# A change to a kernel

A Trainium2 kernel in raw Bass. Each change is traced through the code before it is run; then its result is given, and at the end why.

## The inputs

From the reference program:

~~~python
D_MODEL = 2048
BATCH = 1
SEQ = 512
DEPTH = 1
GRID_W = 64
HEAD_DIM = 128
MIX_WIDTH = D_MODEL
NA_WIDTH = MIX_WIDTH // 2
DA_WIDTH = MIX_WIDTH - NA_WIDTH
NA_HEADS = NA_WIDTH // HEAD_DIM
DA_HEADS = DA_WIDTH // HEAD_DIM
DA_QK_DIM = HEAD_DIM // 2
NA_WIN_ROWS_MAX = 8
NA_WIN_COLS = 16
T5_BUCKETS = 32
T5_MAX_DIST = 128
D_FF = -(-8 * D_MODEL // (3 * 256)) * 256
Q_BLOCK = 128
EPS = 1e-6
PROJ_WIDTH = 3 * NA_WIDTH + 2 * DA_HEADS * 2 * DA_QK_DIM + DA_WIDTH
kernel_name = "hybrid_na_diffattn_adaln_block"
_drawn_inputs = setup_inputs
def setup_inputs(seed: int = 0) -> dict:
    key = jax.random.key(seed)
    ks = jax.random.split(key, 20)
    f32 = jnp.float32
    D = D_MODEL
    nrm = lambda k, shape, s: jax.random.normal(k, shape, f32) * s
    return {
        "x": nrm(ks[0], (BATCH, SEQ, D), 1.0),
        "c": nrm(ks[1], (BATCH, D), 1.0),
        "w_ada": nrm(ks[2], (DEPTH, D, 6 * D), 0.5 * D ** -0.5),
        "b_ada": nrm(ks[3], (DEPTH, 6 * D), 0.01),
        "norm1_g": 1.0 + nrm(ks[4], (DEPTH, D), 0.02),
        "w_in": nrm(ks[5], (DEPTH, D, PROJ_WIDTH), D ** -0.5),
        "na_rpb": nrm(ks[6], (DEPTH, NA_HEADS, 2 * NA_WIN_ROWS_MAX - 1, 2 * NA_WIN_COLS - 1), 0.5),
        "na_out_g": 1.0 + nrm(ks[7], (DEPTH, NA_WIDTH), 0.02),
        "da_lambda": nrm(ks[8], (DEPTH, 4, DA_QK_DIM), 0.1),
        "da_subln_g": 1.0 + nrm(ks[9], (DEPTH, HEAD_DIM), 0.02),
        "t5_table": nrm(ks[10], (T5_BUCKETS, DA_HEADS), 0.5),
        "w_out": nrm(ks[11], (DEPTH, MIX_WIDTH, D), MIX_WIDTH ** -0.5),
        "norm2_g": 1.0 + nrm(ks[12], (DEPTH, D), 0.02),
        "w_gate": nrm(ks[13], (DEPTH, D, D_FF), D ** -0.5),
        "w_up": nrm(ks[14], (DEPTH, D, D_FF), D ** -0.5),
        "w_down": nrm(ks[15], (DEPTH, D_FF, D), D_FF ** -0.5),
        "final_g": 1.0 + nrm(ks[16], (D,), 0.02),
    }
def setup_inputs(seed=0):
    import zlib
    import numpy as np
    out = dict(_drawn_inputs(seed))
    spreads = {}
    factors = {'b_ada': 3.978,
     'norm1_g': 8.0,
     'na_out_g': 8.0,
     'da_lambda': 5.745,
     'da_subln_g': 8.0,
     't5_table': 2.825,
     'norm2_g': 8.0,
     'final_g': 2.906}
    for name, (base, spread) in spreads.items():
        noise = np.random.default_rng([zlib.crc32(name.encode()), seed]).standard_normal(out[name].shape)
        drawn = base * np.exp(spread * noise) if base else spread * noise
        out[name] = __import__('jax').numpy.asarray(drawn.astype(out[name].dtype))
    for name, factor in factors.items():
        out[name] = (out[name] * factor).astype(out[name].dtype)
    return out
~~~

## The kernel

This version passes the check below. Parts that the changes do not touch are left out, as marked.

~~~python
import math
from contextlib import ExitStack
import numpy as np
import concourse.bass as bass
from concourse import mybir
from concourse.alu_op_type import AluOpType as ALU
F32 = mybir.dt.float32
F32R = mybir.dt.float32r
ACT = mybir.ActivationFunctionType
AX = mybir.AxisListType
P = 128
D = 2048
S = 512
KT = D // P
QB = S // P
NH = 16
NAH = 8
GW = 64
WIN = 16
RR, RC = 15, 31
FF = 5632
FT = FF // P
CH = 4
FC = FT // CH
HALF = KT // 2
PW = HALF * P
DK = (6, 5)
EPS = 1e-6
LAM_INIT = 0.8 - 0.6 * math.exp(-0.3 * 0)
BIG = 1e30
LAG = 1
BW = 2 * (NAH - 1) * GW
RAW_A, RAW_B = 6, 4
FIRST = 2
KA, KB = 8, 5
NK = KA + KB
HEAD0 = KT + 2 * KB
WO0 = 6 * NH
assert HEAD0 + 4 * NK == 6 * NK
AO = 8
ADA = {"na4": (6, -6), "da4": (2, 48 - 2 * (NAH + 1)), "da6": (8, 56 - 8 * NK)}
ADA_O = 72
MIX_POOL = 12
MLP0 = WO0 + 2 * KT
CP = 4 * FC + 2 * KT
PAD = 64
def bucket_starts():
    n = np.arange(S)
    large = 8 + np.floor(2 * np.log2(np.maximum(n, 1) / 8) + 1e-9).astype(int)
    b = np.where(n < 8, n, np.minimum(large, 15))
    return [int(np.argmax(b == t)) for t in range(16)] + [S]
def layer(nc, x, c, w_ada, b_ada, norm1_g, w_first, w_in, rpb, na_g, lam_p, sub_g, t5, w_out, norm2_g, w_gu, w_down,
          final_g, out):
    ctx = ExitStack()
    with ctx:
        def sb(name, cols, dt=F32, parts=P):
            return ctx.enter_context(nc.sbuf_tensor(name, [parts, cols], dt))
        def sem(name):
            return ctx.enter_context(nc.semaphore(name))
        def bank(name):
            return ctx.enter_context(nc.psum_tensor(name, [P, S], F32))
        H_hi = sb("H_hi", KT * S, F32R)
        H_lo = sb("H_lo", KT * S, F32R)
        x_at = (nc.sbuf_base + 31) // 32 * 32
        X = sb("X", KT * S)
# ... lines 66 to 71 left out
        sq = sb("sq", 2 * S)
        sqacc = sb("sqacc", S)
        root = sb("root", S)
        rstd = sb("rstd", S)
        ones = sb("ones", P)
# ... lines 77 to 81 left out
        gn1, gn2, gfin = sb("gn1", KT), sb("gn2", KT), sb("gfin", KT)
# ... lines 83 to 89 left out
        LINE = 128
# ... lines 91 to 104 left out
        PT = [[split_att[:, S * (2 * i + w):S * (2 * i + w + 1)] for w in range(2)] for i in range(2)]
# ... lines 106 to 115 left out
        rpb_d = nc.dram_tensor("rpb_d", [2 * PAD + NAH * RR * RC], F32, kind="Internal")
        t5_d = nc.dram_tensor("t5_d", [NAH, 1024], F32, kind="Internal")
        keys_d = nc.dram_tensor("keys_d", [NK, P, S], F32, kind="Internal")
# ... lines 119 to 121 left out
        Ob = bank("O")
        Mb = bank("M")
# ... lines 124 to 148 left out
        last_sq, last_added, diag_made, rstd_spread = sem("last_sq"), sem("last_added"), sem("diag_made"), sem("rstd_spread")
        q_high, k_high, v_high, t_high = sem("q_high"), sem("k_high"), sem("v_high"), sem("t_high")
        q_out, k_out, v_out = sem("q_out"), sem("k_out"), sem("v_out")
        scored, biased, exped = sem("scored"), sem("biased"), sem("exped")
        inv_made, lam_part, probs = sem("inv_made"), sem("lam_part"), sem("probs")
        turned, turned_out = sem("turned"), sem("turned_out")
        v_turned, v_ready = sem("v_turned"), sem("v_ready")
        weighed, o_out = sem("weighed"), sem("o_out")
        o_sq, o_sum, o_log, o_rstd = sem("o_sq"), sem("o_sum"), sem("o_log"), sem("o_rstd")
        bias_in, bias_ok, bias_step = sem("bias_in"), sem("bias_ok"), sem("bias_step")
        acc_zero = sem("acc_zero")
        pool_sq, sq_added = sem("pool_sq"), sem("sq_added")
        na_scaled = sem("na_scaled")
        mix_hi, mix_ready, mix_ready_p = sem("mix_hi"), sem("mix_ready"), sem("mix_ready_p")
        x_new = sem("x_new")
        t_made, h2_hi = sem("t_made"), sem("h2_hi")
        mlp_ready = sem("mlp_ready")
        gated, f_made, f_hi = sem("gated"), sem("f_made"), sem("f_hi")
        dve_passed, pool_passed = sem("dve_passed"), sem("pool_passed")
        y_made, y_out = sem("y_made"), sem("y_out")
        def blocks(ap):
            return ap.rearrange("p (q t) -> p q t", t=P)
        def w_parts(slot):
            if slot < 2:
                return W_hi[:, slot * PW:slot * PW + PW], W_lo[:, slot * PW:slot * PW + PW]
            return W2_hi[:, :], W2_lo[:, :]
        def landings(slot, group):
            return 16 * group + 16 * (3, 3, 4, 4, 1 - NK, 1 - NK)[slot]
        SUM_PE = (5, 7, 9, 11, 13, 15)
        SUM_DVE = tuple(k for k in range(KT) if k not in SUM_PE)
        KEY_SLOTS = (0, 1, 4, 5)
        LATE_SLOTS = (2, 3, 0, 1)
        def piece_no(p, w, each):
            return 4 * p + (HEAD0 + w) if each == 4 else 6 * p + w
        def pieces_of(p):
            return 4 if p < NK else 6
        PAIR1 = [(b, k) for k in range(HALF) for b in range(2)]
        PAIR2 = [(0, k) for k in range(HALF, HALF + LAG)]
        for k in range(HALF + LAG, KT - 1):
            PAIR2 += [(0, k), (1, k - LAG)]
        PAIR2 += [(1, k) for k in range(KT - 1 - LAG, KT - 1)] + [(0, KT - 1), (1, KT - 1)]
        PAIR_SRC = (0, 2, 1, 3)
        def wait_before(eng, passed, what, value):
            eng.wait_ge(what, value)
            if not isinstance(value, int):
                eng.sem_inc(passed, 1)
        def backwards(ap):
            return blocks(ap)[:, :, ::-1]
        def ada_of(p, form):
            each, u0 = ADA[form]
            return each * p + u0, each
        def q_scale(kind):
            return float(P) ** -0.5 if kind == "na" else float(P // 2) ** -0.5
        def score_no(a, kind):
            return 4 * a if kind == "na" else 8 * a - 4 * NAH
        block = ctx.enter_context(nc.Block())
        @block.sync
        def _(sp):
            def load(slot, src, cols):
                sp.dma_start(raw[:, slot * PW:slot * PW + cols], src).then_inc(raw_in[slot], 16)
            def load_head(p, w, each):
                piece = w + 2 * (each == 4 and w >= 2)
                if isinstance(p, int) and p < FIRST:
                    half, c0 = piece % 2, (3 * p + piece // 2) * P
                    sp.dma_start(blocks(raw[:, w * PW:w * PW + PW]),
                                 w_first[HALF * half:HALF * half + HALF, :, c0:c0 + P].rearrange("k p c -> p k c"))\
                        .then_inc(raw_in[w], 16)
                    return
                load(w, w_in[bass.ds(6 * p + (piece - 6 * FIRST), 1)].rearrange("a p n -> (a p) n"), PW)
            def load_key(p):
                sp.dma_start(key_land, keys_d.ap()[bass.ds(p, 1)].rearrange("a p n -> (a p) n")).then_inc(key_in, 16)
            def load_ada(half, u):
                sp.dma_start(adar[:, half * 1024:half * 1024 + 1024],
                             w_ada[bass.ds(64 + u, 1)].rearrange("a p n -> (a p) n")).then_inc(ada_in[half], 16)
            def load_mod(i):
                if i >= 4:
                    sp.wait_ge(mod_dot, i - 3)
                row = 2 * KT * (1 - i // KT) + 2 * (i % KT)
                sp.dma_start(mod_rows[i % 4].rearrange("p (j c) -> p j c", j=2),
                             w_ada[row:row + 2].rearrange("j p c -> p j c")).then_inc(mod_in[i % 4], 16)
            def load_keys(k):
                if k >= 4:
                    sp.wait_ge(lo_done, k - 3)
                r0 = KEY_SLOTS[k % 4] * PW
                sp.dma_start(blocks(raw[:, r0:r0 + 2 * P]),
                             w_first[k].rearrange("p (h w c) -> p h w c", h=2, w=3)[:, :, 1, :]).then_inc(keys_in[k % 4], 16)
                c0 = (k % HALF) * P
                rows = w_in[0:6 * (KA - FIRST)].rearrange("(h w) p c -> p h w c", w=6)
                sp.dma_start(blocks(raw[:, r0 + 2 * P:r0 + KA * P]), rows[:, :, 2 + k // HALF, c0:c0 + P])\
                    .then_inc(keys_in[k % 4], 16)
            def load_late(i):
                slot = LATE_SLOTS[i % 4]
                if i in (2, 3):
                    sp.wait_ge(lo_done, KT - 4 + i - 1)
                elif i >= 4:
                    sp.wait_ge(lo_done, KT + i - 3)
                load(slot, w_in[6 * (KA - FIRST + i // 2) + 2 + i % 2], PW)
# ... lines 246 to 264 left out
            def next_head(p, each, v, loads):
                if v < loads:
                    if loads > each and v >= each:
                        sp.wait_ge(k_out, p + 1)
                    else:
                        sp.wait_ge(lo_done, piece_no(p, v, each) + 1)
                    load_head(p + 1, v, loads)
            for w in range(4):
                next_head(0, 4, w, 4)
            for s in range(4):
                sp.wait_ge(key_stored[s], 16 * len(range(s, NK, 4)))
            sp.wait_ge(k_out, 1)
            load_key(1)
            def head_loads(p, form, each, loads):
                u, dots = ada_of(p, form)
                for v in range(max(dots, loads)):
                    next_head(p, each, v, loads)
                    if v == 3 and loads == 4:
                        sp.wait_ge(k_out, p + 1)
                        load_key(p + 1)
                    if v >= dots:
                        continue
                    if not isinstance(p, int) or u + v >= 2:
                        sp.wait_ge(ada_dot, u + (v - 1))
                    load_ada(v % 2, u + v)
# ... lines 290 to 303 left out
            def load_out_ada(i, v):
                sp.dma_start(first[v], w_ada[bass.ds(AO * i + (64 + ADA_O - AO + v), 1)].rearrange("a p n -> (a p) n"))\
                    .then_inc(first_in[v], 16)
# ... lines 307 to 318 left out
                sp.wait_ge(lo_done, MLP0 - 4 + j + 1)
                load(j, w_gu[PAIR_SRC[j]], PW)
            def mlp_loads(cc, f0):
                n0 = CP * cc + MLP0
                with sp.Fori(f0, FC) as f:
                    for j in range(4):
                        sp.wait_ge(lo_done, n0 + 4 * f + (j - 3))
                        load(j, w_gu[bass.ds(cc * (4 * FC) + 4 * f + j, 1)].rearrange("a p n -> (a p) n"), PW)
                with sp.Fori(0, KT // 2) as m:
                    for j in range(4):
                        sp.wait_ge(lo_done, n0 + 4 * m + (4 * FC + j - 3))
                        src = w_down[bass.ds(cc * KT + 2 * m + j // 2, 1)].rearrange("a p n -> (a p) n")
                        k0 = DK[0] * P * (j % 2)
                        load(j, src[:, k0:k0 + DK[j % 2] * P], DK[j % 2] * P)
            mlp_loads(0, 1)
            with sp.Fori(1, CH) as cc:
                mlp_loads(cc, 0)
            for g in range(KT // 2):
                sp.wait_ge(y_made, 2 * g + 2)
                sp.dma_start(out[:, 2 * g * S:2 * (g + 1) * S], X[:, 2 * g * S:2 * (g + 1) * S]).then_inc(y_out, 16)
            sp.wait_ge(y_out, 16 * KT // 2)
        @block.tensor
        def _(pe):
            def tile(bank, w, j, src_hi, src_lo, k, start, stop):
                wh, wl = w[0][:, j * P:j * P + P], w[1][:, j * P:j * P + P]
                xh, xl = src_hi[:, k * S:k * S + S], src_lo[:, k * S:k * S + S]
                pe.matmul(bank[:, :], wh, xh, start=start, stop=False)
                pe.matmul(bank[:, :], wh, xl, start=False, stop=False)
                return pe.matmul(bank[:, :], wl, xh, start=False, stop=stop)
            def piece(n, slot, bank, src_hi, src_lo, kts, last_k, between=()):
                pe.wait_ge(lo_done, n + 1)
                for j, k in enumerate(kts):
                    if j in between:
                        between[j]()
                    mm = tile(bank, w_parts(slot), j, src_hi, src_lo, k, k == 0, k == last_k)
                mm.then_inc(used, 1)
            def pair(n, banks, ready, between1=(), between2=()):
                for order, slots, n1, between in ((PAIR1, (0, 2), n, between1), (PAIR2, (1, 2), n + 2, between2)):
                    seen = set()
                    for i, (b, k) in enumerate(order):
# ... lines 359 to 366 left out
                        if k % HALF == HALF - 1:
                            mm.then_inc(used, 1)
            def half_kts(h):
                return range(HALF * h, HALF * h + HALF)
            def scores(a, kind, q):
# ... lines 372 to 377 left out
                for m in range(maps):
# ... lines 379 to 384 left out
                    pe.matmul(Sb[t % 2][:, :], qh[r, cols], kl[r, :], start=False, stop=False)
                    pe.matmul(Sb[t % 2][:, :], ql[r, cols], kh[r, :], start=False, stop=True).then_inc(scored, 1)
            def turn_v(a, kind):
                pe.wait_ge(v_out, a + 1)
                if kind == "da" and not (isinstance(a, int) and a == NAH):
                    pe.wait_ge(o_log, a - NAH)
                for k in range(QB):
                    tr = pe.transpose(Mb[:, k * P:k * P + P], vT[:, k * P:k * P + P], ident[:, :])
                tr.then_inc(v_turned, 1)
            def turn_probs(a, k):
                if k == 0:
                    pe.wait_ge(probs, 4 * a + 4)
                if k >= 2 or not isinstance(a, int) or a > 0:
                    pe.wait_ge(turned_out, 4 * a + (k - 1))
                for q in range(QB):
                    tr = pe.transpose(Tb[k % 2][:, q * P:q * P + P], E0[q][:, k * P:k * P + P], ident[:, :])
                tr.then_inc(turned, 1)
            def weigh(a, k):
                if k == 0:
                    pe.wait_ge(v_ready, a + 1)
                    if not isinstance(a, int) or a > 0:
                        pe.wait_ge(o_out, a)
                pe.wait_ge(turned_out, 4 * a + (k + 1))
                hi, lo = PT[k % 2]
                cols = slice(k * P, k * P + P)
                pe.matmul(Ob[:, :], V_hi[:, cols], hi, start=(k == 0), stop=False)
                pe.matmul(Ob[:, :], V_hi[:, cols], lo, start=False, stop=False)
                pe.matmul(Ob[:, :], V_lo[:, cols], hi, start=False, stop=(k == QB - 1)).then_inc(weighed, 1)
            def head_sum(a):
                pe.wait_ge(o_sq, a - (NAH - 1))
                pe.matmul(Mb[:, :], ones[:, :], sq[:, 0:S], start=True, stop=True).then_inc(o_sum, 1)
            def all_sum(n_added):
                pe.wait_ge(sq_added, n_added)
                pe.matmul(Mb[:, :], ones[:, :], sqacc[:, :], start=True, stop=True).then_inc(stat_made, 1)
            def head_piece(p, w, each, between=()):
                piece(piece_no(p, w, each), w % 2, Pb[(w // 2) % 2], H_hi, H_lo, half_kts(w % 2), KT - 1, between)
            def col_sum(n):
                pe.wait_ge(last_added, n)
                for q in range(QB):
                    mm = pe.matmul(Mb[:, q:q + 1], sqacc[:, q * P:q * P + P], ones[:, 0:1], start=True, stop=True)
                mm.then_inc(stat_made, 1)
                for q in range(QB):
                    pe.wait_ge(diag_made, 4 * n + (q - 3))
                    mm = pe.matmul(Mb[:, q * P:q * P + P], ones[:, :], sq[:, S + q * P:S + q * P + P], start=True, stop=True)
                mm.then_inc(rstd_spread, 1)
            def at_mid(f, *args):
                return {HALF // 2: lambda: f(*args)}
            def na_step4(p, a):
                scores(a, "na", 0)
                head_piece(p, 0, 4, {2: lambda: scores(a, "na", 1), 5: lambda: scores(a, "na", 2)})
                head_piece(p, 1, 4, {0: lambda: scores(a, "na", 3), 3: lambda: turn_v(a, "na")})
                pe.wait_ge(v_out, p)
                head_piece(p, 2, 4, {0: lambda: turn_probs(a, 0), 2: lambda: turn_probs(a, 1),
                                     4: lambda: (weigh(a, 0), turn_probs(a, 2)),
                                     7: lambda: (weigh(a, 1), turn_probs(a, 3))})
                pe.wait_ge(q_out, p + 1)
                head_piece(p, 3, 4, {2: lambda: weigh(a, 2), 5: lambda: weigh(a, 3)})
            def da_step4(p, a, prev):
                scores(a, "da", 0)
                head_piece(p, 0, 4, {2: lambda: head_sum(a - 1) if prev else None, 4: lambda: scores(a, "da", 1)})
                head_piece(p, 1, 4, {1: lambda: scores(a, "da", 2), 6: lambda: turn_v(a, "da")})
                pe.wait_ge(v_out, p)
                head_piece(p, 2, 4, {0: lambda: scores(a, "da", 3)})
                pe.wait_ge(q_out, p + 1)
                head_piece(p, 3, 4, {0: lambda: turn_probs(a, 0), 1: lambda: turn_probs(a, 1),
                                     3: lambda: (weigh(a, 0), turn_probs(a, 2)),
                                     5: lambda: (weigh(a, 1), turn_probs(a, 3)), 7: lambda: weigh(a, 2)})
                weigh(a, 3)
# ... lines 453 to 484 left out
            for k in SUM_PE:
                pe.wait_ge(sq_made, k + 1)
                pe.matmul(Mb[:, :], ones[:, :], sq1[k % 4], start=(k == SUM_PE[0]), stop=False).then_inc(sq_summed, 1)
            pe.wait_ge(sq_folded, len(SUM_DVE) - 1)
            pe.matmul(Mb[:, :], ones[:, :], rstd[:, :], start=False, stop=True).then_inc(sq_summed, 1)
            pe.wait_ge(id_ready, 2)
            pe.wait_ge(cs_ready, D // S)
            pe.wait_ge(log_made, 1)
            for k in range(KT):
                pe.wait_ge(lo_done, k + 1)
                pe.wait_ge(h_ready, k + 1)
                for b in range(KA):
                    mm = tile(key_banks[b], w_parts(k % 2), b, H_hi, H_lo, k, k == 0, k == KT - 1)
                mm.then_inc(used, 1)
            for j in range(KB):
                pe.wait_ge(key_out, j + 1 if j < 2 else KA + j - 1)
# ... lines 501 to 503 left out
            for h in range(2):
                head_piece(0, h, 4, {j: lambda k=k: pe.wait_ge(h_shifted, k + 1) for j, k in enumerate(half_kts(h))})
            pe.wait_ge(key_out, NK)
            head_piece(0, 2, 4)
# ... lines 508 to 519 left out
            def mix_tile(k):
                pe.wait_ge(mix_ready_p, k + 1) if k < MIX_POOL else pe.wait_ge(mix_ready, k - MIX_POOL + 1)
# ... lines 522 to 537 left out
            def gate_up(n0, f):
                for g in range(2):
                    yield g
                    for h in range(2):
                        piece(n0 + 4 * f + (2 * g + h), h, Pb[g], H_hi, H_lo, half_kts(h), KT - 1)
            def chunk(cc, peel):
                n0 = CP * cc + MLP0
                f0 = 0
                if peel:
                    pair(n0, Pb, lambda k: pe.wait_ge(mlp_ready, k + 1))
                    f0 = 1
                with pe.Fori(f0, FC) as f:
                    for g in gate_up(n0, f):
                        pe.wait_ge(f_made if g else gated, cc * FC + f)
                with pe.Fori(0, KT // 2) as i:
                    for b in range(2):
                        m = 2 * i + b
                        pe.wait_ge(x_new, cc * KT + m + (KT - 1))
                        for h in range(2):
                            pe.wait_ge(mlp_ready, cc * FC + (KT + (DK[0] if h == 0 else FC)))
                            piece(n0 + 2 * m + (4 * FC + h), h, Tb[b], F_hi, F_lo,
                                  range(DK[0] * h, DK[0] * h + DK[h]), FC - 1)
            chunk(0, True)
            with pe.Fori(1, CH) as cc:
                chunk(cc, False)
            col_sum(2)
        @block.scalar
        def _(act):
            def split(n, slot, raw_slot, count, cols=PW, slot_free=2):
                act.wait_ge(raw_in[raw_slot], count)
                if slot_free:
                    act.wait_ge(used, n + (1 - slot_free))
                act.activation(w_parts(slot)[0][:, 0:cols], raw[:, raw_slot * PW:raw_slot * PW + cols],
                               ACT.Copy).then_inc(hi_done, 1)
            def split_head(p, w, each):
                split(piece_no(p, w, each), w % 2, w, landings(w, p))
            def exp(a, kind, q):
                maps = 1 if kind == "na" else 2
                for m in range(maps):
                    t = q * maps + m
                    act.wait_ge(biased, score_no(a, kind) + (t + 1))
                    e = E0[q] if m == 0 else E1[q % 2]
                    act.activation(e, e, ACT.Exp, bias=nmax[:, t:t + 1], scale=-1.0, accum_out=rs[:, t:t + 1])\
                        .then_inc(exped, 1)
            def take_out(p, w, each, bank, dst, what, scale):
                act.wait_ge(used, piece_no(p, w, each) + 1)
                act.activation(dst, blocks(bank[:, :]) if w == 1 else bank[:, :], ACT.Copy, scale=scale).then_inc(what, 1)
            def take_turned(a, k):
                act.wait_ge(turned, 4 * a + (k + 1))
                if k >= 2 or not isinstance(a, int) or a > 0:
                    act.wait_ge(weighed, 4 * a + (k - 1))
                act.activation(PT[k % 2][0], Tb[k % 2][:, :], ACT.Copy).then_inc(t_high, 1)
            def take_v_high(a):
                act.wait_ge(v_turned, a + 1)
                act.activation(V_hi, Mb[:, :], ACT.Copy).then_inc(v_high, 1)
            def o_square(a):
                act.wait_ge(weighed, 4 * a + 4)
                act.activation(sq[:, 0:S], Ob[:, :], ACT.Square).then_inc(o_sq, 1)
            def inverse_root(width, log_sem, n, done):
                act.activation(root[:, :], Mb[:, :], ACT.Ln, bias=eps[:, 0:1], scale=1.0 / width).then_inc(log_sem, 1)
                act.wait_ge(log_sem, n)
                act.activation(rstd[:, :], root[:, :], ACT.Exp, scale=-0.5).then_inc(done, 1)
            def o_rooted(a):
                act.wait_ge(o_sum, a - (NAH - 1))
                inverse_root(P, o_log, a - (NAH - 1), o_rstd)
            def all_root(n, width):
                act.wait_ge(stat_made, n - 1) if n > 1 else act.wait_ge(sq_summed, len(SUM_PE) + 1)
                inverse_root(width, log_made, n, root_made)
            def col_root(n):
                act.activation(root_warm[:, :], eps[:, :], ACT.Sqrt)
                act.wait_ge(x_new, KT if n == 3 else KT * (CH + 1))
                act.activation(sq[:, 0:S], X[:, (KT - 1) * S:], ACT.Square).then_inc(last_sq, 1)
                if n == 3:
                    split_out(KT // 2, 2, 1, 3)
                act.wait_ge(stat_made, n - 1)
                act.activation(rs[:, 0:QB], Mb[:, 0:QB], ACT.Sqrt, bias=eps[:, 0:1], scale=1.0 / D).then_inc(root_made, 1)
            def take_key(p):
                act.wait_ge(key_in, 16 * p + 16)
                act.activation(k_hi, key_land, ACT.Copy).then_inc(k_high, 1)
            def na_step4(p, pkind, a):
                split_head(p, 1, 4)
# ... lines 619 to 689 left out
            def mix_high(k):
                act.activation(H_hi[:, k * S:k * S + S], X[:, k * S:k * S + S], ACT.Copy).then_inc(mix_hi, 1)
            for dst, src in ((bT, b_ada), (gn1, norm1_g), (gsub, sub_g), (gn2, norm2_g), (gfin, final_g), (gna, na_g)):
                act.dma_start(dst[:, :], src).then_inc(par_in, 16)
            act.dma_start(lams[:, :], lam_p.partition_broadcast(P)).then_inc(par_in, 16)
            def square(k):
                act.wait_ge(x_in[k // 2], 16)
                if k - 4 in SUM_PE:
                    act.wait_ge(sq_summed, SUM_PE.index(k - 4) + 1)
                elif k >= 4:
                    act.wait_ge(sq_folded, max(1, SUM_DVE.index(k - 4)))
                act.activation(sq1[k % 4], X[:, k * S:k * S + S], ACT.Square).then_inc(sq_made, 1)
            for k in range(KT):
# ... lines 703 to 709 left out
            for k in range(KT):
# ... lines 711 to 713 left out
                r0 = KEY_SLOTS[k % 4] * PW
                act.activation(w_parts(k % 2)[0], raw[:, r0:r0 + PW], ACT.Copy).then_inc(hi_done, 1)
                act.wait_ge(xn_made, k + 1)
                act.activation(H_hi[:, k * S:k * S + S], X[:, k * S:k * S + S], ACT.Copy).then_inc(h_hi, 1)
            def split_late(i):
                split(KT + i, i % 2, LATE_SLOTS[i % 4], 16 * (i // 4 + 1))
            def take_early_key(e):
                act.wait_ge(used, KT if e < KA else KT + 2 * (e - KA) + 2)
                if e >= 4:
                    act.wait_ge(key_stored[e % 4], 16 * (e // 4))
                bank = key_banks[e] if e < KA else Pb[(e - KA + 1) % 2]
                act.activation(key_stage[e % 4], bank[:, :], ACT.Copy).then_inc(key_out, 1)
            def shift_high(k):
                act.activation(H_hi[:, k * S:k * S + S], X[:, k * S:k * S + S], ACT.Identity, bias=mod[:, k:k + 1])\
                    .then_inc(shift_hi, 1)
# ... lines 729 to 774 left out
            def split_out(i, j, slot=None, slot_free=2):
                if j == 4:
                    i, j = i + 1, 0
                split(4 * i + (WO0 + j), j % 2 if slot is None else slot, j, landings(j, i + NH),
                      slot_free=slot_free)
# ... lines 780 to 813 left out
            def mlp_group(cc, q):
                return (CP // 4) * cc + q + (NH + KT // 2)
            def split_gu(cc, f, j, slot_free=2):
                split(CP * cc + MLP0 + 4 * f + j, j % 2, j, landings(j, mlp_group(cc, f)), slot_free=slot_free)
            def split_down(cc, i, j):
                split(CP * cc + MLP0 + 4 * i + (4 * FC + j), j % 2, j, landings(j, mlp_group(cc, i + FC)), DK[j % 2] * P)
            def gate_up(cc, f, nxt):
# ... lines 821 to 832 left out
                act.wait_ge(f_made, cc * FC + f + 1)
                act.activation(F_hi[:, bass.ds(f * S, S)], ftile, ACT.Copy).then_inc(f_hi, 1)
            def down(cc, i, nxt):
                for j in range(1, 4):
                    split_down(cc, i, j)
                if nxt:
                    nxt()
            def chunk(cc, last_one, f0=0):
                if f0:
                    gate_up(cc, 0, lambda: split_gu(cc, 1, 0, 4))
                with act.Fori(f0, FC - 1) as f:
                    gate_up(cc, f, lambda: split_gu(cc, f + 1, 0))
                gate_up(cc, FC - 1, lambda: split_down(cc, 0, 0))
                with act.Fori(0, KT // 2 - 1) as i:
                    down(cc, i, lambda: split_down(cc, i + 1, 0))
                down(cc, KT // 2 - 1, None if last_one else lambda: split_gu(cc + 1, 0, 0))
            chunk(0, False, 1)
            with act.Fori(1, CH - 1) as cc:
                chunk(cc, False)
            chunk(CH - 1, True)
            col_root(4)
        @block.vector
        def _(dve):
            def split(n, slot, raw_slot, cols=PW):
                dve.wait_ge(hi_done, n + 1)
                hi, lo = w_parts(slot)
                dve.tensor_tensor(lo[:, 0:cols], raw[:, raw_slot * PW:raw_slot * PW + cols], hi[:, 0:cols].bitcast(F32),
                                  ALU.subtract).then_inc(lo_done, 1)
            def split_head(p, w, each):
                split(piece_no(p, w, each), w % 2, w)
            def dot(wt, acc, count_sem):
                half = acc % 2
                dve.tensor_tensor_reduce(wt, wt, csb[:, half * 1024:half * 1024 + 1024], 1.0, 0.0, ALU.mult, ALU.add,
                                         st[:, acc:acc + 1]).then_inc(count_sem, 1)
            def ada(p, form, v):
                u, _ = ada_of(p, form)
                if v == 0:
                    dve.wait_ge(kept, p)
                dve.wait_ge(ada_in[v % 2], 8 * u + 16 * (v // 2 + 1))
                dot(adar[:, (v % 2) * 1024:(v % 2) * 1024 + 1024], v, ada_dot)
# ... lines 873 to 890 left out
            def normalise(a, kind, q):
                t0 = score_no(a, kind)
                if kind == "na":
                    if q == 0:
                        dve.wait_ge(exped, t0 + 4)
                        dve.reciprocal(rr[:, 0:4], rs[:, 0:4]).then_inc(inv_made, 1)
                        dve.wait_ge(inv_made, a + 1)
                    dve.tensor_scalar(E0[q], E0[q], rr[:, q:q + 1], None, ALU.mult).then_inc(probs, 1)
                    return
                dve.wait_ge(exped, t0 + (2 * q + 2))
# ... lines 901 to 912 left out
            def take_v(a):
                dve.wait_ge(v_high, a + 1)
                dve.tensor_tensor(V_lo, Mb[:, :], V_hi.bitcast(F32), ALU.subtract).then_inc(v_ready, 1)
            def turned_low(a, k):
                dve.wait_ge(t_high, 4 * a + (k + 1))
                hi, lo = PT[k % 2]
                dve.tensor_tensor(lo, Tb[k % 2][:, :], hi.bitcast(F32), ALU.subtract).then_inc(turned_out, 1)
            def q_low(a, bank, kind):
                dve.wait_ge(q_high, a + 1)
                dve.scalar_tensor_tensor(blocks(q_lo[:, :]), backwards(bank[:, :]), -q_scale(kind), blocks(q_hi.bitcast(F32)),
                                         ALU.mult, ALU.subtract).then_inc(q_out, 1)
            def k_low(a, src):
                dve.wait_ge(k_high, a + 1)
                dve.tensor_tensor(k_lo[:, :], src, k_hi.bitcast(F32), ALU.subtract).then_inc(k_out, 1)
            def take_o(a, kind):
                dst = blocks(X[:, bass.ds(a * S, S)])
                if kind == "na":
                    dve.wait_ge(weighed, 4 * a + 4)
                    dve.tensor_copy(dst, backwards(Ob[:, :])).then_inc(o_out, 1)
                    return
                dve.wait_ge(o_rstd, a - (NAH - 1))
                dve.scalar_tensor_tensor(dst, backwards(Ob[:, :]), gsub[:, 0:1], backwards(rstd[:, :]), ALU.mult, ALU.mult)\
                    .then_inc(o_out, 1)
            def col_rstd(n):
                dve.wait_ge(sq_added, NAH + (n - 2) * (KT - 1))
                dve.wait_ge(last_sq, n - 2)
                dve.tensor_tensor(sqacc[:, :], sqacc[:, :], sq[:, 0:S], ALU.add).then_inc(last_added, 1)
                if n == 3:
                    split(MLP0 + 2, 1, 2)
                dve.wait_ge(root_made, n)
                dve.reciprocal(rr[:, 0:QB], rs[:, 0:QB]).then_inc(rstd_made, 1)
                dve.wait_ge(rstd_made, n - 2)
                for q in range(QB):
                    dve.tensor_scalar(sq[:, S + q * P:S + q * P + P], ident[:, :], rr[:, q:q + 1], None, ALU.mult)\
                        .then_inc(diag_made, 1)
                dve.wait_ge(rstd_spread, n - 2)
            def all_rstd(n):
                dve.wait_ge(root_made, n)
            def keep(p, form):
                u, each = ada_of(p, form)
                dve.wait_ge(ada_dot, u + each)
                dve.tensor_copy(modp[:, bass.ds(u + 64, each)], st[:, 0:each]).then_inc(kept, 1)
# ... lines 955 to 1070 left out
            def na_scale(ks):
                for k in ks:
                    xk = X[:, k * S:k * S + S]
                    dve.scalar_tensor_tensor(xk, xk, gna[:, k:k + 1], rstd[:, :], ALU.mult, ALU.mult)\
                        .then_inc(na_scaled, 1)
            def add_mod(lo, hi, done):
                halves = modp[:, 2 * lo:2 * hi].rearrange("p (n h) -> p n h", h=2)
                dve.tensor_tensor(mod[:, lo:hi], halves[:, :, 0], halves[:, :, 1], ALU.add).then_inc(mod_ready, 1)
                dve.wait_ge(mod_ready, done + 1)
                dve.tensor_tensor(mod[:, lo:hi], mod[:, lo:hi], bT[:, lo:hi], ALU.add).then_inc(mod_ready, 1)
                dve.wait_ge(mod_ready, done + 2)
# ... lines 1082 to 1094 left out
            def mod_row(i):
                dve.wait_ge(mod_in[i % 4], 16 * (i // 4 + 1))
                col = KT + i if i < KT else i - KT
                dve.tensor_tensor_reduce(mod_rows[i % 4], mod_rows[i % 4], csb[:, :], 1.0, 0.0, ALU.mult, ALU.add,
                                         modp[:, col:col + 1]).then_inc(mod_dot, 1)
            def scale_column(k):
                dve.wait_ge(mod_dot, k + 1)
                dve.tensor_scalar(s1[:, k:k + 1], modp[:, KT + k:KT + k + 1], mod[:, KT + k:KT + k + 1], gn1[:, k:k + 1],
                                  ALU.add, ALU.mult).then_inc(s1_made, 1)
            def scale_x(k):
                xk = X[:, k * S:k * S + S]
                dve.wait_ge(s1_made, k + 1)
                dve.scalar_tensor_tensor(xk, xk, s1[:, k:k + 1], rstd[:, :], ALU.mult, ALU.mult).then_inc(xn_made, 1)
            def h_low(k):
                dve.wait_ge(h_hi, k + 1)
                dve.tensor_tensor(H_lo[:, k * S:k * S + S], X[:, k * S:k * S + S],
                                  H_hi[:, k * S:k * S + S].bitcast(F32), ALU.subtract).then_inc(h_ready, 1)
            def split_keys(k):
                dve.wait_ge(hi_done, k + 1)
                hi, lo = w_parts(k % 2)
                r0 = KEY_SLOTS[k % 4] * PW
                dve.tensor_tensor(lo, raw[:, r0:r0 + PW], hi.bitcast(F32), ALU.subtract).then_inc(lo_done, 1)
# ... lines 1117 to 1127 left out
            def split_late(i):
                split(KT + i, i % 2, LATE_SLOTS[i % 4])
            def shift_low(k):
                dve.wait_ge(shift_hi, k + 1)
                dve.scalar_tensor_tensor(H_lo[:, k * S:k * S + S], X[:, k * S:k * S + S], mod[:, k:k + 1],
                                         H_hi[:, k * S:k * S + S].bitcast(F32), ALU.add, ALU.subtract)\
                    .then_inc(h_shifted, 1)
# ... lines 1135 to 1142 left out
            for m in range(2):
                dve.tensor_tensor_reduce(lams[:, 128 * m:128 * m + 64], lams[:, 128 * m:128 * m + 64], lams[:, 128 * m + 64:128 * m + 128],
                                         1.0, 0.0, ALU.mult, ALU.add, ldot[:, m:m + 1]).then_inc(lam_dot, 1)
            dve.tensor_scalar(gsub[:, :], gsub[:, :], 1.0 - LAM_INIT, None, ALU.mult).then_inc(kept, 1)
            split_head(0, 0, 4)
            for k in range(HALF):
# ... lines 1149 to 1175 left out
            def mix_low(k):
                dve.wait_ge(mix_hi, k + 1)
                dve.tensor_tensor(H_lo[:, k * S:k * S + S], X[:, k * S:k * S + S],
                                  H_hi[:, k * S:k * S + S].bitcast(F32), ALU.subtract).then_inc(mix_ready, 1)
# ... lines 1180 to 1200 left out
            def update_x(m, bank, g0, n_used):
                dve.wait_ge(used, n_used)
                xm = X[:, bass.ds(m * S, S)]
                dve.scalar_tensor_tensor(xm, bank[:, :], mod[:, bass.ds(m + g0, 1)], xm, ALU.mult, ALU.add)\
                    .then_inc(x_new, 1)
# ... lines 1206 to 1209 left out
                def ada_out(v):
                    dve.wait_ge(first_in[v], 16 * i)
                    dot(first[v], v, first_dot)
# ... lines 1213 to 1257 left out
            def scaled(k):
                if k >= 4:
                    dve.wait_ge(mlp_ready, k - 3)
                dve.scalar_tensor_tensor(E0[k % 4], X[:, k * S:k * S + S], s2[:, k:k + 1], Mb[:, :],
                                         ALU.mult, ALU.mult).then_inc(t_made, 1)
            def h2_low(k):
                dve.wait_ge(h2_hi, k + 1)
                dve.scalar_tensor_tensor(H_lo[:, k * S:k * S + S], E0[k % 4], mod[:, 3 * KT + k:3 * KT + k + 1],
                                         H_hi[:, k * S:k * S + S].bitcast(F32), ALU.add, ALU.subtract)\
                    .then_inc(mlp_ready, 1)
# ... lines 1268 to 1275 left out
            def gate_up(cc, f, last_one):
# ... lines 1277 to 1284 left out
                dve.wait_ge(mlp_ready, t + KT)
                dve.tensor_tensor(ftile, gate, Pb[1][:, :], ALU.mult).then_inc(f_made, 1)
                dve.wait_ge(f_hi, t + 1)
                dve.tensor_tensor(F_lo[:, bass.ds(f * S, S)], ftile, F_hi[:, bass.ds(f * S, S)].bitcast(F32),
                                  ALU.subtract).then_inc(mlp_ready, 1)
            def down(cc, i, nxt):
                n = CP * cc + MLP0 + 4 * FC + 4 * i
                split(n + 1, 1, 1, DK[1] * P)
                split(n + 2, 0, 2, DK[0] * P)
                update_x(2 * i, Tb[0], 5 * KT, n + 2)
                split(n + 3, 1, 3, DK[1] * P)
                if nxt:
                    split(n + 4, 0, 0, nxt)
                update_x(2 * i + 1, Tb[1], 5 * KT, n + 4)
            def chunk(cc, last_one, f0=0):
                if f0:
                    gate_up(cc, 0, False)
                with dve.Fori(f0, FC - 1) as f:
                    gate_up(cc, f, False)
                gate_up(cc, FC - 1, True)
                with dve.Fori(0, KT // 2 - 1) as i:
                    down(cc, i, DK[0] * P)
                down(cc, KT // 2 - 1, 0 if last_one else PW)
            chunk(0, False, 1)
            with dve.Fori(1, CH - 1) as cc:
                chunk(cc, False)
            chunk(CH - 1, True)
            col_rstd(4)
            for k in range(KT):
                xk = X[:, k * S:k * S + S]
                dve.scalar_tensor_tensor(xk, xk, gfin[:, k:k + 1], Mb[:, :], ALU.mult, ALU.mult).then_inc(y_made, 1)
        @block.gpsimd
        def _(pool):
            small = raw[0:NAH, 2 * PW:3 * PW]
            rpb_rows = raw[0:NAH, 3 * PW:3 * PW + RR * RC]
            t5_cols = raw[0:NAH, 3 * PW + S:3 * PW + S + 32]
            zeros = raw[0:1, 3 * PW + S + 32:3 * PW + S + 32 + PAD]
            pool.dma_start(rpb_rows, rpb).then_inc(tab_in, 16)
            pool.dma_start(t5_cols, t5).then_inc(tab_in, 16)
            pool.memset(small[0:NAH, :], 0.0).then_inc(tab_ready, 1)
            pool.memset(zeros, 0.0).then_inc(tab_ready, 1)
            pool.memset(ident[:, :], 0.0).then_inc(id_ready, 1)
            pool.memset(sqacc[:, :], 0.0).then_inc(acc_zero, 1)
            pool.wait_ge(tab_in, 32)
            pool.tensor_scalar(rpb_rows, rpb_rows, -1.0, None, ALU.mult).then_inc(tab_ready, 1)
            pool.tensor_scalar(t5_cols, t5_cols, -1.0, None, ALU.mult).then_inc(tab_ready, 1)
            pool.wait_ge(tab_ready, 4)
            starts = bucket_starts()
            for t in range(16):
# ... lines 1334 to 1350 left out
            def grid_of():
                return bias.rearrange("p (i c) -> p i c", c=GW)
            def na_bias_load(a):
                grid = grid_of()
                for r in range(2):
                    src = bass.AP(rpb_d, PAD + r * RC + WIN - GW,
                                  [[RR * RC, NAH], [1, GW], [RC, 2 * (NAH - 1)], [1, GW]])
                    pool.dma_start(grid[GW * r:GW * r + GW], src[bass.ds(a, 1)].rearrange("a p i c -> (a p) i c"))\
                        .then_inc(bias_in, 16)
# ... lines 1360 to 1374 left out
            def na_bias(a):
                na_bias_load(a)
                na_bias_mask(a)
            def da_bias(a):
                src = bass.AP(t5_d, 0, [[1024, NAH], [1, P], [1, BW]])
                pool.dma_start(bias, src[bass.ds(a - NAH, 1)].rearrange("a p u -> (a p) u")).then_inc(bias_in, 16)
            def add_square(k, n):
                xk = X[:, bass.ds(k * S, S)]
                pool.tensor_tensor(sq[:, S:2 * S], xk, xk, ALU.mult).then_inc(pool_sq, 1)
                pool.wait_ge(pool_sq, n + 1)
                pool.tensor_tensor(sqacc[:, :], sqacc[:, :], sq[:, S:2 * S], ALU.add).then_inc(sq_added, 1)
                pool.wait_ge(sq_added, n + 1)
            pool.wait_ge(id_ready, 2)
            pool.wait_ge(acc_zero, 1)
# ... lines 1389 to 1407 left out
            for k in range(MIX_POOL):
                pool.wait_ge(mix_hi, k + 1)
                pool.tensor_tensor(H_lo[:, k * S:k * S + S], X[:, k * S:k * S + S], H_hi[:, k * S:k * S + S].bitcast(F32),
                                   ALU.subtract).then_inc(mix_ready_p, 1)
            for g in range(4):
                pool.wait_ge(mix_ready_p, 4 * g + 4) if g < MIX_POOL // 4 else \
                    pool.wait_ge(mix_ready, 4 * g + 4 - MIX_POOL)
                pool.dma_start(X[:, 4 * g * S:4 * (g + 1) * S], x[:, 4 * g * S:4 * (g + 1) * S]).then_inc(xb_in[g], 16)
            pool.wait_ge(acc_zero, 2)
            with pool.Fori(0, KT - 1) as m:
                pool.wait_ge(x_new, m + 1)
                add_square(m, m + NAH)
            pool.wait_ge(stat_made, 2)
            pool.memset(sqacc[:, :], 0.0).then_inc(acc_zero, 1)
            pool.wait_ge(acc_zero, 3)
            with pool.Fori(0, KT - 1) as m:
                pool.wait_ge(x_new, m + (CH * KT + 1))
                add_square(m, m + (NAH + KT - 1))
def kernel(x, c, w_ada, b_ada, norm1_g, w_in, na_rpb, na_out_g, da_lambda, da_subln_g, t5_table, w_out, norm2_g,
           w_gate, w_up, w_down, final_g):
    import concourse.bacc as bacc
    from concourse.bass_utils import run_bass_kernel_spmd
    def columns(v):
        return np.asarray(v).reshape(-1, P).T
    def pieces(w, blocks):
        return np.asarray(w).reshape(2, HALF, P, blocks, P).transpose(3, 0, 2, 1, 4).reshape(2 * blocks, P, PW)
    wi = np.asarray(w_in[0]).reshape(D, 2, 3, NAH, P).transpose(0, 1, 3, 2, 4).reshape(D, 3 * D)
    n_first = 3 * FIRST * P
    gu = np.stack([pieces(w_gate[0], FT).reshape(FT, 2, P, PW), pieces(w_up[0], FT).reshape(FT, 2, P, PW)], axis=1)
    arrays = {
        "x": np.asarray(x)[0].T.reshape(KT, P, S).transpose(1, 0, 2).reshape(P, KT * S),
        "c": np.asarray(c),
        "w_ada": np.asarray(w_ada[0]).T.reshape(6 * KT, P, 2, 1024).transpose(0, 2, 1, 3).reshape(12 * KT, P, 1024),
        "b_ada": columns(b_ada[0]), "norm1_g": columns(norm1_g[0]),
        "w_first": wi[:, :n_first].reshape(KT, P, n_first),
        "w_in": pieces(wi[:, n_first:], 3 * (NH - FIRST)),
        "rpb": np.asarray(na_rpb[0]).reshape(NAH, RR * RC),
        "na_g": columns(na_out_g[0]),
        "lam_p": np.asarray(da_lambda[0]).reshape(4 * 64),
        "sub_g": columns(da_subln_g[0]),
        "t5": np.asarray(t5_table).T,
        "w_out": pieces(w_out[0], KT),
        "norm2_g": columns(norm2_g[0]),
        "w_gu": gu.reshape(4 * FT, P, PW),
        "w_down": np.asarray(w_down[0]).reshape(CH, FC, P, KT, P).transpose(0, 3, 2, 1, 4).reshape(CH * KT, P, FC * P),
        "final_g": columns(final_g),
    }
    nc = bacc.Bacc("TRN2", target_bir_lowering=False, num_devices=1)
    ins, args = {}, []
    for name, a in arrays.items():
        a = np.ascontiguousarray(a)
        ins["in_" + name] = a
        args.append(nc.dram_tensor("in_" + name, a.shape, mybir.dt.from_np(a.dtype), kind="ExternalInput").ap())
    args.append(nc.dram_tensor("out_0", (P, KT * S), F32, kind="ExternalOutput").ap())
    layer(nc, *args)
    r = run_bass_kernel_spmd(nc, [ins], core_ids=[0])
    y = r.results[0]["out_0"]
    return np.ascontiguousarray(y.reshape(P, KT, S).transpose(1, 0, 2).reshape(D, S).T).reshape(1, S, D)
~~~

## The check

Each version is built for the chip and then run in the instruction-level simulator with its race detector on. The run must end, and the outputs must be finite and agree with the reference within bounds. A version can fail by a data race, a semaphore race, a deadlock, NaN or inf, wrong values, a read of memory that it has not written, or a refusal by the build. The simulator fills memory that was never written with NaN and refuses most reads of bytes that still belong to an earlier tile. The race detector takes semaphore waits and drains, with what follows from them, as order. Queue order serves between TensorE's matmuls and transposes, except in the row-tile case below; on another engine it does not order a compute instruction's write after an earlier compute instruction's read, whatever the distance. It also counts as data races, when nothing orders them, two engines on one PSUM bank and 32-partition quadrant, reads included; two matmuls from different row tiles of one tiling mode into one bank and quadrant; and two Pool instructions in which different Q7 cores both read or both write the same 16 partitions, the cores being counted from each operand's start partition. A wait on an engine's compute instruction covers its earlier compute instructions. Most reads of SBUF or PSUM bytes last written under another tensor's name are refused, padding included.

## Change 1, to the kernel above

~~~diff
--- before.py
+++ after.py
@@ -41,6 +41,7 @@
 ADA = {"na4": (6, -6), "da4": (2, 48 - 2 * (NAH + 1)), "da6": (8, 56 - 8 * NK)}
 ADA_O = 72
 MIX_POOL = 12
+Y_POOL = (3, 7, 11, 13)
 MLP0 = WO0 + 2 * KT
 CP = 4 * FC + 2 * KT
 PAD = 64
@@ -166,6 +167,7 @@
         gated, f_made, f_hi = sem("gated"), sem("f_made"), sem("f_hi")
         dve_passed, pool_passed = sem("dve_passed"), sem("pool_passed")
         y_made, y_out = sem("y_made"), sem("y_out")
+        y_scaled, spread_kept, y_made_p = sem("y_scaled"), sem("spread_kept"), sem("y_made_p")
         def blocks(ap):
             return ap.rearrange("p (q t) -> p q t", t=P)
         def w_parts(slot):
@@ -334,7 +336,9 @@
             with sp.Fori(1, CH) as cc:
                 mlp_loads(cc, 0)
             for g in range(KT // 2):
-                sp.wait_ge(y_made, 2 * g + 2)
+                sp.wait_ge(y_made, len([k for k in range(2 * g + 2) if k not in Y_POOL]))
+                if 2 * g + 1 in Y_POOL:
+                    sp.wait_ge(y_made_p, Y_POOL.index(2 * g + 1) + 1)
                 sp.dma_start(out[:, 2 * g * S:2 * (g + 1) * S], X[:, 2 * g * S:2 * (g + 1) * S]).then_inc(y_out, 16)
             sp.wait_ge(y_out, 16 * KT // 2)
         @block.tensor
@@ -851,6 +855,12 @@
                 chunk(cc, False)
             chunk(CH - 1, True)
             col_root(4)
+            for k in Y_POOL:
+                act.wait_ge(sq_added, NAH + (KT - 1) + k + 1)
+                act.activation(X[:, k * S:k * S + S], X[:, k * S:k * S + S], ACT.Copy, scale=gfin[:, k:k + 1])\
+                    .then_inc(y_scaled, 1)
+            act.wait_ge(rstd_spread, 2)
+            act.activation(rstd[:, :], Mb[:, :], ACT.Copy).then_inc(spread_kept, 1)
         @block.vector
         def _(dve):
             def split(n, slot, raw_slot, cols=PW):
@@ -1311,8 +1321,9 @@
             chunk(CH - 1, True)
             col_rstd(4)
             for k in range(KT):
-                xk = X[:, k * S:k * S + S]
-                dve.scalar_tensor_tensor(xk, xk, gfin[:, k:k + 1], Mb[:, :], ALU.mult, ALU.mult).then_inc(y_made, 1)
+                if k not in Y_POOL:
+                    xk = X[:, k * S:k * S + S]
+                    dve.scalar_tensor_tensor(xk, xk, gfin[:, k:k + 1], Mb[:, :], ALU.mult, ALU.mult).then_inc(y_made, 1)
         @block.gpsimd
         def _(pool):
             small = raw[0:NAH, 2 * PW:3 * PW]
@@ -1423,6 +1434,10 @@
             with pool.Fori(0, KT - 1) as m:
                 pool.wait_ge(x_new, m + (CH * KT + 1))
                 add_square(m, m + (NAH + KT - 1))
+            pool.wait_ge(spread_kept, 1)
+            for i, k in enumerate(Y_POOL):
+                pool.wait_ge(y_scaled, i + 1)
+                pool.tensor_tensor(X[:, k * S:k * S + S], X[:, k * S:k * S + S], rstd[:, :], ALU.mult).then_inc(y_made_p, 1)
 def kernel(x, c, w_ada, b_ada, norm1_g, w_in, na_rpb, na_out_g, da_lambda, da_subln_g, t5_table, w_out, norm2_g,
            w_gate, w_up, w_down, final_g):
     import concourse.bacc as bacc
~~~

### Trace

1. The hunks in order.
 - Constant `Y_POOL = (3, 7, 11, 13)`.
 - Three new semaphores: `y_scaled`, `spread_kept`, `y_made_p`.
 - The store loop on sync: the waits on `y_made` are recounted, and a wait on `y_made_p` is added for g = 1, 3, 5, 6.
 - ScalarE after `col_root(4)`: four in-place copies of X tiles scaled by `gfin`, then a wait on `rstd_spread`, then a copy of bank M into `rstd`.
 - VectorE: the final loop skips the four tiles and still reads `Mb`.
 - GpSimd: after its last loop it multiplies four X tiles by `rstd`.

2. Store counts. Can a tile leave before it is finished, or can a wait never be met?
 - g=0 waits for `y_made` 2 (k=0,1).
 - g=1 counts k in 0..3 without 3, so 3, and `y_made_p` 1.
 - g=2 waits for 5 (0,1,2,4,5).
 - g=3 waits for 6 and `y_made_p` 2.
 - g=5 waits for 9 (k below 12 without 3, 7, 11) and `y_made_p` 3.
 - g=6 takes k below 14, minus four, so 10, and `y_made_p` index 3 + 1 = 4.
 - g=7 waits for 12. VectorE makes exactly 16 - 4 = 12 increments.
 Every Pool tile is the odd one of its group, so `2 * g + 1 in Y_POOL` catches all four. The counts agree.

3. ScalarE waits on `sq_added`. `act.wait_ge(sq_added, NAH + (KT - 1) + k + 1)` is 24 + k: 27 for k=3, 31, 35, and 37 for k=13. Pool's second loop runs `add_square(m, m + (NAH + KT - 1))` with n = m + 23, and its add lifts the count to m + 24. For m=3 that is 27, for m=13 it is 37, and the last, m=14, gives 38. `col_rstd(4)` waits for 8 + 2*15 = 38, which agrees. The value 24 + k therefore means that Pool has read X tile k and its square has been added. Before that, Pool waited for `x_new` at m + 65, the last chunk's update of tile m by VectorE. ScalarE's overwrite thus follows both the final write and Pool's read of tile k. VectorE does not touch that tile afterwards. This access closes.

4. Could these waits close a cycle? `col_root(4)` on ScalarE waits for `x_new` 80 and `stat_made` 3. The latter needs `last_added`, which needs `sq_added` 38 and `last_sq` 2. So by the end of `col_root(4)` the count of 38 has been met and the four new waits pass. `rstd_spread` 2 needs `diag_made` from VectorE after `root_made` 4, which ScalarE has already issued. Pool waits for `spread_kept`, which needs only `rstd_spread`. No wait points backwards, so no deadlock appears.

5. New operands. `gfin[:, k:k + 1]` is a [P,1] SBUF scale on ScalarE, which the Trainium skill's ScalarE page lists as a legal pointer operand. `gfin` was loaded by ScalarE's own DMA with `par_in`. The wait on `par_in` is in left-out lines, and VectorE used the same `gfin` in the passing code. Pool's `tensor_tensor` reads only SBUF (`X`, `rstd`), so no PSUM operand reaches GpSimd. `rstd` is a [P, S] fp32 tensor, 512 columns against bank M's 512.

6. The write of `rstd` by ScalarE. Who read it before? `take_o` and `na_scale` on VectorE did, in the attention and mixing phases. `col_root` at n=3 and n=4 writes `rs`, not `rstd`. VectorE has since passed `root_made` 4, `diag_made` and the matmuls that produced `rstd_spread` 2, and ScalarE waits on that. So the old VectorE reads are ordered before the write. Pool reads `rstd` only after `spread_kept` 1. Its X operands come after `y_scaled` i+1, in the same order in which ScalarE issues. This closes.

7. Bank M after the spread. PE fills it in `col_sum(2)`: four matmuls of `ones` with the diagonal blocks, the last with `.then_inc(rstd_spread, 1)`. ScalarE then runs

 `act.wait_ge(rstd_spread, 2)`
 `act.activation(rstd[:, :], Mb[:, :], ACT.Copy).then_inc(spread_kept, 1)`

 and VectorE, at the end of `col_rstd(4)`, runs `dve.wait_ge(rstd_spread, n - 2)`, the same value 2. Straight after comes k=0 of the final loop: `dve.scalar_tensor_tensor(xk, xk, gfin..., Mb[:, :], ...)`. Is there an order between the ScalarE read and the VectorE reads? `spread_kept` is waited on by Pool alone. VectorE waits on nothing between `rstd_spread` and its twelve reads. ScalarE waits on no `y_made`. Neither `y_scaled` nor `y_made_p` returns to VectorE. The two engines are released by one increment and both read bank M on all 128 partitions, so all four quadrants are shared.

8. Does it matter that both only read? The Trainium skill's PSUM page states that a ScalarE read together with a VectorE read in one bank and quadrant raises the collision error, with wrong data in most colliding reads; the check counts reads too. In the passing code VectorE was the only reader of bank M at this point, and earlier ScalarE reads of `Mb` in `col_root` precede the PE's overwrite through `root_made` and `diag_made`. The new ScalarE copy has no such chain. Even if ScalarE arrives late, after its four scaled copies, VectorE's series of twelve 512-column reads has no ordered relation to it.

9. Remaining places. Pool and VectorE work on different X tiles. Sync's store of tiles 2g and 2g+1 follows both writers. Pool's in-place multiply uses the same 128 partitions for every operand, so each core stays on its own 16. The values would be X·gfin·rstd in a different multiplication order, which is only rounding. None of these adds a fault.

10. Weighing: counts, cycles, operands and the SBUF accesses hold. The ScalarE copy of `Mb` against VectorE's `Mb` reads is unordered whatever the schedule, so the forecast is a data race on PSUM bank M, met just after the second `rstd_spread` increment.

Verdict before the run: it fails with a data race (chance of passing: 3 in 100).

### Result

The version failed with a data race.

~~~text
PsumBankConflict: PSUM bank conflict (core 0): Activation READ(M) and the earlier DVE READ(M) both use PSUM bank 7, partitions 0-31, and nothing orders them: the earlier instruction is DVE instruction #1586 and engine Activation is only synchronized with DVE instructions through #1574.
Prior Instruction I-7737 : DVE TensorScalarPtr out=[dt.float32@X_set+7680:[[8192, 128], [1, 512]]] in=[dt.float32@X_set+7680:[[8192, 128], [1, 512]], dt.float32@gfin_set+15:[[16, 128], [1, 1]], dt.float32@M_set:[[512, 128], [1, 512]]] op0=AluOpType.mult reverse0=False op1=AluOpType.mult reverse1=False apply_transpose=False is_tensor_scalar_addr=False is_scalar_tensor_tensor=True is_tensor_tensor_scan=False negate_second_output=False  update:S[y_made]++1
Current Instruction I-5771 : ACT Activation wait:S[rstd_spread]>=2 out=[dt.float32@rstd_set:[[512, 128], [1, 512]]] in=[dt.float32@M_set:[[512, 128], [1, 512]], 0, 1, 0] func=ActivationFunctionType.Copy  update:S[spread_kept]++1
~~~

## Trying a fix

Steps 7 and 8 found this. The Activation READ(M) is the copy into `rstd`; DVE instruction #1586 is the k=15 multiply, while Activation is synchronized only through #1574. `spread_kept` must reach VectorE before its twelve reads; a ScalarE wait on `y_made` would delay Pool too.

~~~diff
--- before.py
+++ after.py
@@ -1321,4 +1321,5 @@
             chunk(CH - 1, True)
             col_rstd(4)
+            dve.wait_ge(spread_kept, 1)
             for k in range(KT):
                 if k not in Y_POOL:
~~~

Every VectorE read of bank M in the final loop now follows the ScalarE copy, which is the only other reader after the spread. No cycle appears: the copy needs `rstd_spread` 2, whose `diag_made` increments VectorE issues before the new wait, and `sq_added` 38 is met before them. `spread_kept` rises once, so both waiters use 1. The remaining risk is a fault hidden in Pool's multiplies or the stores, whose counts held in steps 2 and 6. Chance of passing: 93 in 100.

The patched version passed the check.

The run confirms, in the simulator alone and on no chip, that VectorE's wait on `spread_kept` orders the two readers of bank M and that the check found no second fault in this version. It cures the fault and keeps all four Pool tiles. VectorE's twelve multiplies now also follow ScalarE's four scaled copies, so that overlap is given up. Moving the `Mb` copy ahead of those copies, with the new wait kept, looks able to keep it; not run.

## Why change 1 failed

Two reads by two engines on one PSUM bank and quadrant need an order between them: the check says so, and the Trainium skill's PSUM page agrees. Before the change, VectorE alone read the spread in bank M.

A chip would be at risk too: the PSUM page reports error 1004 and mostly wrong data when such reads overlap. Overlap here is likely, since VectorE makes twelve in a row; not run.

The trace in hindsight. Steps 7 and 8 decided it. Steps 2 and 3 hold when recounted: `y_made` reaches 12, and the `sq_added` waits are 27, 31, 35 and 37, against 38 at the end. Step 6 lists only some old readers of `rstd` (`scale_x` and a TensorE sum also read it), but they too lie far earlier. Step 9 errs in speaking of a different multiplication order: the old instruction and the new pair both multiply X by `gfin` first and by the spread second, so the order is the same; that no fault comes from the values still holds. Step 5 rests on left-out lines for the `par_in` wait. The pass of the patched version, which keeps the stores, the `sq_added` waits and the Pool multiply as they were, settles those doubts for the simulator. The trace named no second fault, and the run showed none.

To carry over. When a change makes a second engine access a PSUM bank and quadrant, even only to read, check that a wait, or a chain of waits, orders the two accesses; a shared wait on the producer orders neither against the other, and the check and the PSUM page both count read against read.
